# A change to a kernel

A Trainium2 kernel in Tile for eight cores. Each change is traced through the code before it is run; then its result is given, and at the end why.

## The inputs

From the reference program:

~~~python
D_MODEL = 2048
BATCH = 1
SEQ = 256
DEPTH = 2
MIX_WIDTH = D_MODEL
GLA_HEADS = 8
GLA_DV = (MIX_WIDTH // 2) // GLA_HEADS
GLA_DK = GLA_DV // 2
GLA_GATE_RANK = 16
GLA_GATE_TAU = 16.0
GLA_CHUNK = 64
SB_HEADS = 8
SB_DH = (MIX_WIDTH // 2) // SB_HEADS
SB_BLOCK = 128
D_FF = 4 * D_MODEL
EPS = 1e-6
COL_SIZES = (
    GLA_HEADS * GLA_DK,
    GLA_HEADS * GLA_DK,
    GLA_HEADS * GLA_DV,
    GLA_HEADS * GLA_DV,
    GLA_GATE_RANK,
    SB_HEADS * SB_DH,
    SB_HEADS * SB_DH,
    SB_HEADS * SB_DH,
)
D_IN = sum(COL_SIZES)
COL_SPLITS = tuple(int(v) for v in np.cumsum(COL_SIZES)[:-1])
kernel_name = "hybrid_gla_stickbreaking_parallel_heads"
_drawn_inputs = setup_float32
def setup_float32(seed: int = 0) -> dict:
    key = jax.random.key(0)
    ks = jax.random.split(key, 16)
    f32 = jnp.float32
    nrm = lambda k, shape, s: jax.random.normal(k, shape, f32) * s
    gain = lambda k, shape: 1.0 + 0.02 * jax.random.normal(k, shape, f32)
    return {
        "x": jax.random.normal(ks[0], (BATCH, SEQ, D_MODEL), f32),
        "attn_norm": gain(ks[1], (DEPTH, D_MODEL)),
        "w_in": nrm(ks[2], (DEPTH, D_MODEL, D_IN), D_MODEL ** -0.5),
        "w_gate_up": nrm(ks[3], (DEPTH, GLA_GATE_RANK, GLA_HEADS * GLA_DK), GLA_GATE_RANK ** -0.5),
        "b_gate": nrm(ks[4], (DEPTH, GLA_HEADS * GLA_DK), 0.1),
        "gla_out_norm": gain(ks[5], (DEPTH, GLA_DV)),
        "sb_q_norm": gain(ks[6], (DEPTH, SB_DH)),
        "sb_k_norm": gain(ks[7], (DEPTH, SB_DH)),
        "sb_out_norm": gain(ks[8], (DEPTH, SB_DH)),
        "w_o": nrm(ks[9], (DEPTH, MIX_WIDTH, D_MODEL), MIX_WIDTH ** -0.5),
        "mlp_norm": gain(ks[10], (DEPTH, D_MODEL)),
        "w_up": nrm(ks[11], (DEPTH, D_MODEL, D_FF), D_MODEL ** -0.5),
        "w_down": nrm(ks[12], (DEPTH, D_FF, D_MODEL), D_FF ** -0.5),
    }
def setup_float32(seed=0):
    import zlib
    import numpy as np
    out = dict(_drawn_inputs(seed))
    spreads = {}
    factors = {'b_gate': 2.973,
     'gla_out_norm': 6.064,
     'sb_q_norm': 7.746,
     'sb_k_norm': 8.0,
     'sb_out_norm': 3.82}
    for name, (base, spread) in spreads.items():
        noise = np.random.default_rng([zlib.crc32(name.encode()), seed]).standard_normal(out[name].shape)
        drawn = base * np.exp(spread * noise) if base else spread * noise
        out[name] = __import__('jax').numpy.asarray(drawn.astype(out[name].dtype))
    for name, factor in factors.items():
        out[name] = (out[name] * factor).astype(out[name].dtype)
    return out
def setup_inputs():
    return {k: jnp.asarray(v).astype(jnp.bfloat16) for k, v in setup_float32(0).items()}
~~~

## The kernel

This version passes the check below. Parts that the changes do not touch are left out, as marked.

~~~python
from contextlib import ExitStack
from concourse import bass, mybir
from concourse.replica_groups import get_cc_xor_peer_info
D, T, L = 2048, 256, 2
EPS = 1e-6
F32, BF, FH = mybir.dt.float32, mybir.dt.bfloat16, mybir.dt.float16
AF = mybir.ActivationFunctionType
ALU = mybir.AluOpType
GROUPS = [list(range(8))]
CORES = ("core_a", "core_b", "hbm")
H = 128
OWN = ("hbm", "core_a", "core_b")
def blk(r):
    return 4 * (r % 2) + r // 2
def rank_of(b):
    return 2 * (b % 4) + b // 4
def input_shard_spec():
    return {
        "x": (None, None, "hbm"),
        "attn_norm": (None, "hbm"),
        "w_in": (None, "hbm", None),
        "w_gate_up": (None, None, CORES),
        "b_gate": (None, CORES),
        "w_o": (None, None, OWN),
        "mlp_norm": (None, OWN),
        "w_up": (None, None, CORES),
        "w_down": (None, CORES, None),
    }
def kernel(tc, ins, outs):
    nc = tc.nc
    V, S, G, PE, SP = nc.vector, nc.scalar, nc.gpsimd, nc.tensor, nc.sync
    out = outs[0]
    with ExitStack() as es:
        cst = es.enter_context(tc.sbuf_pool(name="cst", bufs=1))
# ... lines 35 to 40 left out
        jp = nc.s_assert_within(SP.partition_id() >> 1, 0, 3, skip_runtime_bounds_check_because=own)
        par = nc.s_assert_within(V.partition_id() & 1, 0, 1, skip_runtime_bounds_check_because=own)
        chain, pending, held = [], [], []
        def sync_dep(d, on, why):
            tc.add_manual_dep(
                d.ins, on.ins.name,
                mybir.DependencyInfo(mybir.DependencyClass.Sync, mybir.DependencyReason.DATA),
                reason=why,
            )
        def wdma(o, i, depth, anchor=None):
            d = SP.dma_start(out=o, in_=i)
            if anchor is not None:
                sync_dep(d, anchor, "the static schedule")
            if len(chain) >= depth:
                sync_dep(d, chain[-depth], "throttle")
            while held:
                sync_dep(d, held.pop(), "behind an exchange")
            chain.append(d)
        def later(o, i, name=None):
            pending.append((o, i, name))
        xin = wp.tile([128, 2, D // 2], BF, name="xin", tag="wdn3")
        xown = act.tile([128, 2, 256], BF, name="xown", tag="x1_1")
        xr = ins["x"][0].rearrange("(h p) d -> p h d", p=128)
        for h in range(2):
            SP.dma_start(out=xin[:, h], in_=xr[:, h])
        g0r = cst.tile([8, 128], BF, name="g0r")
        S.dma_start(out=g0r[:], in_=ins["attn_norm"][0].rearrange("(a p) -> a p", p=128))
        lrw = [cst.tile([128, 8, 16], BF, name=f"lrw{l}") for l in range(L)]
        w1, w_o = [None, None], [None, None]
        wup = [[None] * 4, [None] * 4]
        wdn = [[None] * 4, [None] * 4]
        def small():
            gnb = cst.tile([128, 3, 2], BF, name="gnb")
            SP.dma_start(out=gnb[:, 0], in_=ins["mlp_norm"][0].rearrange("(a p) -> p a", p=128))
            SP.dma_start(out=gnb[:, 1], in_=ins["mlp_norm"][1].rearrange("(a p) -> p a", p=128))
            hnb = cst.tile([128, 4, 2], BF, name="hnb")
            for i, n in enumerate(("gla_out_norm", "sb_out_norm", "sb_q_norm", "sb_k_norm")):
                SP.dma_start(out=hnb[:, i], in_=ins[n].rearrange("l p -> p l"))
            bgb = cst.tile([128, 2, 64], BF, name="bgb")
            bgs = ins["b_gate"]
            SP.dma_start(out=bgb[:], in_=bgs[:, :].rearrange("(o l) f -> o l f", o=1).broadcast_to([128, 2, 64]))
            wgu = cst.tile([16, 2, 64], BF, name="wgu")
            SP.dma_start(out=wgu[:], in_=ins["w_gate_up"].rearrange("l r f -> r l f"))
            return gnb, hnb, bgb, wgu
        def load_w1(l):
            put = later if l else (lambda o, i, name: wdma(o, i, 4))
            w1[l] = wp.tile([128, 8, 1536], BF, name="w1")
            wi = ins["w_in"][l].rearrange("(a p) f -> p a f", p=128)
            put(lrw[l][:], wi[:, :, 3072:3088], f"lr{l}")
            def pair(name, dst, base):
                n = 4 if l else 8
                for k in range(0, 8, n):
                    put(w1[l][:, k:k + n, dst:dst + 256], wi[:, k:k + n, bass.ds(jp * 256 + base, 256)], f"{name}{l}")
            pair("sq", 0, 3088)
            pair("sk", 256, 4112)
            if not l:
                first.append(small())
            for e in range(2):
                for i in range(2):
                    put(w1[l][:, :, 512 + 128 * e + 64 * i:576 + 128 * e + 64 * i],
                        wi[:, :, bass.ds(jp * 128 + (512 * i + 64 * e), 64)], f"qk{l}")
            pair("g", 768, 2048)
            pair("v", 1024, 1024)
            pair("sv", 1280, 5136)
        def load_wo(l):
            w_o[l] = wp.tile([128, 16, 256], BF, name="wo")
            wo = ins["w_o"][l].rearrange("(a p) f -> p a f", p=128)
            for j in range(4):
                later(w_o[l][:, 4 * j:4 * j + 4], wo[:, 4 * j:4 * j + 4], f"wo{l}")
        def load_up(l, j):
            wu = ins["w_up"][l].rearrange("(a p) f -> p a f", p=128)
            t = wup[l][j] = wp.tile([128, 16, 256], BF, name="wup", tag=f"wup{j}")
            for q in range(4):
                later(t[:, 4 * q:4 * q + 4], wu[:, 4 * q:4 * q + 4, 256 * j:256 * j + 256], f"up{l}{j}")
        def load_dn(l, j):
            wd = ins["w_down"][l].rearrange("(a p) f -> p a f", p=128)
            t = wdn[l][j] = wp.tile([128, 8, 512], BF, name="wdn", tag=f"wdn{j}")
            for q in range(4):
                later(t[:, 2 * q:2 * q + 2], wd[:, 2 * q:2 * q + 2, 512 * j:512 * j + 512], f"dn{l}{j}")
        first = []
        load_w1(0)
        gnb, hnb, bgb, wgu = first[0]
        for h in range(2):
            SP.dma_start(out=xown[:, h], in_=xr[:, h, bass.ds(jp * 256, 256)])
        gob = cst.tile([128, 2], BF, name="gob")
        SP.dma_start(out=gob[:], in_=ins["attn_norm"][1, bass.ds(jp * 256, 256)].rearrange("(a p) -> p a", p=128))
        warm = cst.tile([128, 128], BF, name="warm")
        V.memset(warm[:], 0.0)
        epsc = cst.tile([128, 1], F32, name="epsc")
        V.memset(epsc[:], EPS)
        onesf = cst.tile([128, 128], F32, name="onesf")
        G.memset(onesf[:], 1.0)
        def tri(name, dt, pattern, base, cm, op, fill_in, fill_out):
            a = cst.tile([128, 128], F32, name=name + "f")
            G.memset(a[:], fill_in)
            G.affine_select(out=a[:], in_=a[:], pattern=pattern, compare_op=op, fill=fill_out, base=base, channel_multiplier=cm)
            if dt == F32:
                return a
            b = cst.tile([128, 128], dt, name=name)
            G.tensor_copy(b[:], a[:])
            return b
        up_ = [[1, 128]]
        identf = tri("identf", F32, up_, 0, -1, ALU.is_equal, 1.0, 0.0)
        identb = cst.tile([128, 128], BF, name="identb")
# ... lines 145 to 151 left out
        nones = cst.tile([128, 128], FH, name="nones")
        G.memset(nones[:], -1.0)
        omean = cst.tile([128, 128], BF, name="omean")
        G.memset(omean[:], 1.0 / 128.0)
        ocol = cst.tile([128, 1], BF, name="ocol")
        G.memset(ocol[:], 1.0)
        g0 = cst.tile([128, 8], F32, name="g0")
        gn = cst.tile([128, 3, 2], F32, name="gn")
        G.tensor_copy(gn[:, 0:2], gnb[:, 0:2])
        G.tensor_copy(gn[:, 2], gob[:])
        hn = cst.tile([128, 4, 2], F32, name="hn")
        G.tensor_copy(hn[:, 0:2], hnb[:, 0:2])
        G.tensor_scalar(hn[:, 2], hnb[:, 2], float(128 ** -0.5), None, ALU.mult)
        G.tensor_copy(hn[:, 3], hnb[:, 3])
        bg = cst.tile([128, 2, 64], F32, name="bg")
        G.tensor_copy(bg[:], bgb[:])
        yg = [act.tile([128, 8, 258], FH, name=f"yg{h}") for h in range(2)]
        yh = [act.tile([128, 8, H], FH, name=f"yh{h}") for h in range(2)]
        bo1 = [act.tile([128, 2, 3, H], FH, name=f"bo1{h}") for h in range(2)]
        bo2 = [act.tile([128, 2, 4, H], FH, name=f"bo2{h}") for h in range(2)]
        rc1 = [act.tile([128, 3, H], FH, name=f"rc1{h}") for h in range(2)]
        rc2 = [act.tile([128, 4, H], FH, name=f"rc2{h}") for h in range(2)]
        sx = act.tile([128, 2], F32, name="sx")
        rx = act.tile([128, 2], F32, name="rx")
        mg = [act.tile([128, 8, 2, H], FH, name=f"mg{h}") for h in range(2)]
        y1 = [act.tile([128, 8, 258], FH, name=f"y1{h}") for h in range(2)]
        dg = [act.tile([128, 8, 256], BF, name=f"dg{h}") for h in range(2)]
        xres = [act.tile([128, 2, H], F32, name=f"xres{h}") for h in range(2)]
        kk = [act.tile([64, H], F32, name=f"kk{h}") for h in range(2)]
        kh = [act.tile([128, H], FH, name=f"kh{h}") for h in range(2)]
        vv = [act.tile([128, 256], FH, name=f"vv{h}") for h in range(2)]
        Qp = [act.tile([128, H], BF, name=f"Qp{h}") for h in range(2)]
        Kp = [act.tile([128, 4, H], BF, name=f"Kp{h}") for h in range(2)]
        la = [act.tile([128, 128], F32, name=f"la{h}") for h in range(2)]
# ... lines 186 to 190 left out
        def pst(tag, shape, dt=F32, bufs=1):
            return ps.tile(shape, dt, name="ps_" + tag, tag=tag, bufs=bufs)
        class Sched:
            def __init__(self):
                self.t, self.pe, self.ev, self.mm, self.chains = 0.0, 0.0, {}, 0, []
                self.block, self.load, self.last = 0, 15.5, None
            def now(self):
                return self.t + self.pe
            def set(self, name, delay):
                self.ev[name] = self.now() + delay
            def add(self, gen):
                self.chains.append([gen, 0, lambda: 0.0, len(self.chains)])
            def run(self):
                while self.chains:
                    if self.block == 0 and pending and self.t >= self.load:
                        o, i, name = pending.pop(0)
                        print("VT pump", name, round(self.t+8.7,1), round(self.load+8.7,1)); wdma(o, i, 4, self.last)
                        cost = 0.8
                        self.load = max(self.load + cost, self.t + cost - 0.5)
                        self.ev[name] = self.load + 2.0 if not any(p[2] == name for p in pending) else 1e9
                        continue
                    best, soon = None, None
                    for c in self.chains:
                        r = c[2]()
                        if r is None:
                            continue
                        if r <= self.t and (best is None or (c[1], c[3]) < (best[1], best[3])):
                            best = c
                        if soon is None or r < soon:
                            soon = r
                    if best is None:
                        if self.block == 0 and pending:
                            soon = self.load if soon is None else min(soon, self.load)
                        assert soon is not None, "schedule is stuck"
                        if soon - self.t > 0.7 and self.t > 5.0:
                            pw = pst("t", [128, 128], F32, 2)
                            for _ in range(int((soon - self.t) * 0.45 / 0.107)):
                                PE.matmul(pw[:], warm[:], warm[:], start=True, stop=True)
                        self.t = soon
                        continue
                    self.pe = 0.0
                    try:
                        rank, cond = next(best[0])
                    except StopIteration:
                        self.chains.remove(best)
                        self.t += self.pe
                        continue
                    self.t += self.pe
                    self.pe = 0.0
                    best[1], best[2] = rank, cond
        sch = Sched()
        def after(rank, delay):
            t = sch.now() + delay
            return rank, lambda: t
        def wait(rank, *names):
            return rank, lambda: None if any(sch.ev.get(n, 1e9) == 1e9 for n in names) else max(sch.ev[n] for n in names)
        def slot(rank):
            return rank, lambda: 0.0 if sch.mm < 4 else None
        def mm(o, l_, r_, **kw):
            n = 1
            for s in r_.shape[1:]:
                n *= s
            sch.pe += max(n, 64) / (1950.0 if sch.t > 16 else 1200.0)
            sch.last = PE.matmul(o, l_, r_, **kw)
        def tr(o, i, ident):
            sch.pe += 128 / 1950.0
            sch.last = PE.transpose(o, i, ident)
        def bcast(h, dst, src, pat, kind, name, prod, delay):
            with tc.collective(replica_groups=GROUPS, shared_outs=[dst], sems=1, alternate_barrier_sems=True, stream=f"s{h}") as cc:
                (recv,) = cc.sems
                inc = cc.remote_dma_broadcast_einops(dst, src, remote_sem=recv, **{kind: pat})
                cc.wait_inc(recv, inc, acquire=[dst])
            sch.set(name, delay + 2.4); print("VT send", name, round(sch.now()+8.7,1))
            sch.load = max(sch.load, sch.now() + delay) + 1.5
            sch.block -= 1
            held.append(prod)
        def swap(stream, dst, src, name, delay):
            with tc.collective(replica_groups=GROUPS, shared_outs=[dst], sems=1, alternate_barrier_sems=True, stream=stream) as cc:
                (recv,) = cc.sems
                for arm in tc.SwitchCoreId([mybir.EngineType.Pool], n=128):
                    to = get_cc_xor_peer_info(arm.logical, 1, node_id_4=arm.node_id_4)
                    cc.remote_dma(dst, src(arm.logical & 1), remote_sem=recv, pid=to.peer_pid,
                                  routing_id=to.peer_routing_id, dma_engine_mask=to.peer_dma_mask)
                    inc = bin(to.peer_dma_mask).count("1")
                cc.wait_inc(recv, inc, acquire=[dst])
            sch.set(name, delay + 2.3); print("VT send", name, round(sch.now()+8.7,1))
            sch.load = max(sch.load, sch.now() + delay) + 0.4
        RT, RO, RP, RM = 0, 1, 2, 3
        def rms_a(ssq, power, name):
            ln = tmp.tile([128, 1], F32, name="ln")
            S.activation(ln[:], ssq, AF.Ln, bias=epsc[:], scale=1.0 / D)
            r = act.tile([128, 1], F32, name=name)
            S.activation(r[:], ln[:], AF.Exp, scale=power)
            dg_ = act.tile([128, 128], F32, name=name + "d", tag="rd" + name[-1])
            V.tensor_scalar(dg_[:], identf[:], r[:], None, ALU.mult)
            return r, dg_
        def rms_b(dg_, name):
            pr = pst("t", [128, 128], F32, 2)
            mm(pr[:], onesf[:], dg_[:], start=True, stop=True)
            sch.pe += 0.2
            rb = act.tile([128, 128], F32, name=name + "b", tag=("rb" if name[1] != "m" else "rn") + name[-1])
            V.tensor_copy(rb[:], pr[:])
            return rb
        def row_sum(src):
            ssq = tmp.tile([128, 1], F32, name="ssq")
            V.reduce_sum(ssq[:], src[:, :, 256:258].bitcast(BF), axis=mybir.AxisListType.XY)
            return ssq
        r_in, st, x1s = [None, None], [None, None], [None, None]
        def xload(h):
            if h == 0:
                pt = pst("t", [128, 8], BF, 2)
                tr(pt[:], g0r[:], identb[0:8, 0:8])
                V.tensor_copy(g0[:], pt[:])
            yield 0, lambda: 3.9 + 0.8 * h
            sq = tmp.tile([128, D // 2], BF, name="sqjunk", tag="part")
            S.activation(sq[:], xin[:, h], AF.Square, accum_out=sx[:, h:h + 1])
            for j in range(2):
                pt = pst("mm", [128, 4, 128], BF, 4)
                for i in range(4):
                    k = 4 * j + i
                    tr(pt[:, i], xin[:, h, 128 * k:128 * k + 128], identb[:])
                V.tensor_tensor(yh[h][:, 4 * j:4 * j + 4], pt[:], g0[:, 4 * j:4 * j + 4].unsqueeze(2).broadcast_to([128, 4, H]), ALU.mult)
                yield after(0, 0)
            sch.set(f"yh{h}0", 0.8)
            if h:
                load_wo(0)
                for j in range(4):
                    load_up(0, j)
                for j in range(4):
                    load_dn(0, j)
                swap("s0", rx[:], lambda b: sx[:], "rx", 1.0)
                yield wait(RT, "rx")
                ssq = tmp.tile([128, 2], F32, name="ssq2")
                V.tensor_tensor(ssq[:], sx[:], rx[:], ALU.add)
                for g in range(2):
                    r, dgm = rms_a(ssq[:, g:g + 1], -0.5, f"r0{g}")
                    r_in[g] = (r, dgm)
                yield after(RT, 1.0)
                for g in range(2):
                    r, dgm = r_in[g]
                    r_in[g] = (r, rms_b(dgm, f"r0{g}"))
                sch.set("rb0", 0.2)
            yield RM, lambda: 18.5
            pt = pst("t", [128, 2, 128], BF, 2)
            for i in range(2):
                tr(pt[:, i], xown[:, h, 128 * i:128 * i + 128], identb[:])
            V.tensor_copy(xres[h][:], pt[:])
        WEST = {"lr": 5.4, "sq": 7.0, "sk": 8.6, "qk": 12.4, "g": 13.9, "v": 15.4, "sv": 17.0}
        for n, t in WEST.items():
            sch.ev[f"{n}0"] = t
        def project(l, h):
            y = yh[h]
            if l:
                yield wait(RP, f"yg{h}{l}", "mg10")
                V.tensor_copy(y[:].rearrange("p (j a) t -> p j (a t)", j=4),
                              yg[h][:].rearrange("p (j b) f -> p j b f", b=2)[:, :, bass.ds(par, 1), 0:256])
                ssq = row_sum(yg[h])
                r, dgm = rms_a(ssq[:], -0.5, f"r1{h}")
                yield after(RP, 0.5)
            yield wait(RP, *([] if l else [f"yh{h}0"]), f"sq{l}")
            yield slot(RP)
            sch.mm += 1
            w = w1[l]
            p1 = pst("mm", [128, 2, 2, H], F32, 4)
            def heads(p, i, c, first):
                for e in range(2):
                    for k in range(8):
                        mm(p[:, e, i], w[:, k, c + 128 * e:c + 128 * e + 128], y[:, k], start=(first and e == 0 and k == 0), stop=(k == 7), skip_group_check=True)
                    if e == 0:
                        yield after(RP, 0)
            yield from heads(p1, 0, 0, True)
            yield wait(RP, f"sk{l}")
            yield from heads(p1, 1, 256, False)
            if l:
                rb = rms_b(dgm, f"r1{h}")
            else:
                yield wait(RP, "rb0")
                r, rb = r_in[h]
            rb4 = rb[:].unsqueeze(1).unsqueeze(1).broadcast_to([128, 2, 2, H])
            V.tensor_tensor(bo1[h][:, :, 0:2], p1[:], rb4, ALU.mult)
            sch.mm -= 1
            yield wait(RP, f"lr{l}")
            pl = pst("t", [16, H], F32, 2)
            for k in range(8):
# ... lines 375 to 377 left out
            swap(f"s{h}", rc1[h][:], lambda b: bo1[h][:, 1 - b], f"p1{h}{l}", 0.5)
            yield wait(RP, f"qk{l}")
            yield slot(RP)
            sch.mm += 1
            p2 = pst("mm", [128, 2, 2, H], F32, 4)
            yield from heads(p2, 0, 512, True)
            yield wait(RP, f"g{l}")
            yield from heads(p2, 1, 768, False)
            V.tensor_tensor(bo2[h][:, :, 0:2], p2[:], rb4, ALU.mult)
            sch.mm -= 1
            yield wait(RP, f"v{l}")
            yield slot(RP)
            sch.mm += 1
            p3 = pst("mm", [128, 2, 2, H], F32, 4)
            for i in range(2):
                if i:
                    yield wait(RP, f"sv{l}")
                for k in range(8):
                    mm(p3[:, i], y[:, k], w[:, k, 1024 + 256 * i:1280 + 256 * i], start=(k == 0 and i == 0), stop=(k == 7), skip_group_check=True)
# ... lines 397 to 404 left out
        def gla(l, h):
            nb = 1 + h
            yield wait(RT, f"p2{h}{l}", f"z{h}{l}", f"eq{h}{l}", *([f"gk{l}"] if h else []))
            eq, ek = eqs[h]
            K, psc = Kp[h], zss[h][:, 2:4]
            b2 = bo2[h][:, bass.ds(par, 1)]
            qs = tmp.tile([64, H], F32, name="qs")
# ... lines 412 to 425 left out
            sc = scs[h] = tmp.tile([128, 2, H], BF, name="sc")
# ... lines 427 to 429 left out
            gt = gts[h] = tmp.tile([128, H], F32, name="gt")
            V.tensor_tensor(gt[:], b2[:, :, 1], rc2[h][:, 1:2], ALU.add)
            sg = sgs[h] = tmp.tile([128, H], F32, name="sg")
# ... lines 433 to 435 left out
            if h == 0:
                e2 = tmp.tile([64, 1], F32, name="e2")
                V.tensor_tensor(e2[:], eq[:, 63:64], eq[:, 127:128], ALU.mult)
                V.scalar_tensor_tensor(Kp[1][0:64, 2, 0:64], kk[0][:, 0:64], e2[:], ek[:, 0:64], ALU.mult, ALU.mult)
                V.scalar_tensor_tensor(Kp[1][0:64, 2, 64:128], kk[0][:, 64:128], eq[:, 127:128], ek[:, 64:128], ALU.mult, ALU.mult)
                sch.set(f"gk{l}", 0)
            sch.set(f"sc{h}{l}", 0.6)
        def attn(l, h):
            nb = 1 + h
            yield wait(RT, f"p1{h}{l}", *([f"kh{l}"] if h else []))
            b1 = bo1[h][:, bass.ds(par, 1)]
            sqk = tmp.tile([128, 2, H], F32, name="sqk")
            V.tensor_tensor(sqk[:].unsqueeze(1), b1[:, :, 0:2], rc1[h][:, 0:2].unsqueeze(1), ALU.add)
            sq2 = tmp.tile([128, 2, H], BF, name="sq2")
            S.activation(sq2[:], sqk[:], AF.Square)
            lrs = tmp.tile([16, H], FH, name="lrs")
            V.tensor_tensor(lrs[:], b1[0:16, :, 2], rc1[h][0:16, 2:3], ALU.add)
# ... lines 453 to 457 left out
            rs = tmp.tile([128, 2, H], F32, name="rs")
            S.activation(rs[:], pss[:], AF.Ln, bias=epsc[:])
            S.activation(rs[:], rs[:], AF.Exp, scale=-0.5)
            zg = tmp.tile([128, 64], F32, name="zg")
            V.tensor_tensor(zg[:], pz_[:], bg[:, l], ALU.add)
            az = tmp.tile([128, 64], F32, name="az")
# ... lines 464 to 466 left out
            qh = tmp.tile([128, H], FH, name="qh")
# ... lines 468 to 477 left out
            sp = tmp.tile([128, 2, H], F32, name="sp")
# ... lines 479 to 481 left out
            sph = tmp.tile([128, 2, H], FH, name="sph")
# ... lines 483 to 491 left out
            eq = tmp.tile([64, H], F32, name="eq")
            ek = tmp.tile([64, H], F32, name="ek")
# ... lines 494 to 503 left out
            aw = tmp.tile([128, 2, H], FH, name="aw")
            S.activation(aw[:, 0:nb], pz[:, 0:nb], AF.Exp)
            yield after(RT, 0.3)
            yield wait(RT, f"sc{h}{l}")
            sc, gt, sg = scs[h], gts[h], sgs[h]
            po = zs[:, 0:2]
# ... lines 510 to 513 left out
            osq = tmp.tile([128, 2, H], BF, name="osq")
            S.activation(osq[:], po, AF.Square)
            pg = tmp.tile([128, H], F32, name="pg")
            V.scalar_tensor_tensor(pg[:], po[:, 0], hn[:, 0, l:l + 1], gt[:], ALU.mult, ALU.mult)
            yield after(RT, 0.6)
            sch.block += 1; print("VT blk", round(sch.now()+8.7,1))
            pso = pst("t", [128, 2, H], F32, 2)
            mm(pso[:], omean[:], osq[:], start=True, stop=True)
            ro = tmp.tile([128, 2, H], F32, name="ro", tag="rs")
            S.activation(ro[:], pso[:], AF.Ln, bias=epsc[:])
            V.scalar_tensor_tensor(ro[:, 0], sg[:], 2.0, ro[:, 0], ALU.mult, ALU.add)
            S.activation(ro[:], ro[:], AF.Exp, scale=-0.5)
            mx = tmp.tile([128, 2, H], FH, name="mx")
            V.tensor_tensor(mx[:, 0], pg[:], ro[:, 0], ALU.mult)
            last = V.scalar_tensor_tensor(mx[:, 1], po[:, 1], hn[:, 1, l:l + 1], ro[:, 1], ALU.mult, ALU.mult)
            bcast(h, mg[h][:], mx[:], "R p a f -> S p R a f", "repeat", f"mg{h}{l}", last, 2.0)
        def stats_send(h, x, gain, dst, name):
            sch.block += 1; print("VT blk", round(sch.now()+8.7,1))
            snd = tmp.tile([128, 258], FH, name="snd")
            xs = tmp.tile([128, 2, H], BF, name="xs")
            S.activation(xs[:], x[:], AF.Square)
            for a in range(2):
                V.tensor_scalar(snd[:, 128 * a:128 * a + 128], x[:, a], gain[:, a:a + 1], None, ALU.mult)
            yield after(RT, 1.0)
            pq = pst("t", [128, 1], F32, 2)
            for a in range(2):
                mm(pq[:], xs[:, a], ocol[:], start=(a == 0), stop=(a == 1))
            V.tensor_copy(snd[:, 256:257].bitcast(BF), pq[:])
            last = V.tensor_tensor(snd[:, 257:258].bitcast(BF), pq[:], snd[:, 256:257].bitcast(BF), ALU.subtract)
            bcast(h, dst[:], snd[:], "R p f -> S p R f", "repeat", name, last, 0.6)
        def outp(l, h):
            yield wait(RO, f"mg{h}{l}", f"wo{l}")
            yield slot(RO)
            sch.mm += 1
# ... lines 548 to 554 left out
            x1 = x1s[h] = act.tile([128, 2, H], F32, name=f"x1_{h}")
# ... lines 556 to 560 left out
        def mlpstat(l, h):
            yield wait(RT, f"y1{h}{l}")
            ssq = row_sum(y1[h])
            r, dgm = rms_a(ssq[:], -1.0, f"rm{h}")
            yield after(RT, 2.0)
            st[h] = (r, rms_b(dgm, f"rm{h}") if l == 0 else None)
            sch.set(f"st{h}{l}", 0.3)
        def mlp(l, h):
            yield wait(RM, f"y1{h}{l}")
            up = tmp.tile([128, 8, H], BF, name="up")
            for q in range(4):
                yield wait(RM, f"up{l}{q}")
                yield slot(RM)
                sch.mm += 1
# ... lines 575 to 584 left out
                rl = tmp.tile([128, 2, H], F32, name="rl")
# ... lines 586 to 589 left out
            if l == 0:
                pt = tmp.tile([128, 8, 256], BF, name="part")
                for j in range(8):
                    yield wait(RM, f"dn{l}{j // 2}")
                    yield slot(RM)
                    sch.mm += 1
                    if j == 7:
                        sch.block += 1; print("VT blk", round(sch.now()+8.7,1))
                    pm = pst("mm", [128, 256], F32, 4)
                    for m in range(2):
                        c = 256 * (j % 2) + 128 * m
                        for k in range(8):
                            mm(pm[:, 128 * m:128 * m + 128], wdn[l][j // 2][:, k, c:c + 128], up[:, k],
                               start=(k == 0 and m == 0), stop=(k == 7), skip_group_check=True)
                        if m == 0:
                            yield after(RM, 0)
# ... lines 606 to 615 left out
            for a in range(2):
                pt = tmp.tile([128, 8, 128], BF, name="partl", tag="part")
                for j in range(4):
                    yield wait(RM, f"dn{l}{j}")
                    yield slot(RM)
                    sch.mm += 1
                    pm = pst("mm", [128, 256], F32, 4)
                    w = wdn[l][j][:].rearrange("p k (s a f) -> p k s a f", s=2, a=2)
                    for k in range(8):
                        mm(pm[:], up[:, k], w[:, k, :, a], start=(k == 0), stop=(k == 7))
                        if k == 3:
                            yield after(RM, 0)
                    r0 = rank_of(2 * j)
                    last = (S.copy if j % 2 == 0 else V.tensor_copy)(pt[:, r0:r0 + 3:2], pm[:].rearrange("p (s f) -> p s f", s=2))
                    sch.mm -= 1
                    if j < 3:
                        yield after(RM, 0)
                sch.block += 1; print("VT blk", round(sch.now()+8.7,1))
                bcast(h, dgl(h, a), pt[:], "R p S f -> S p R f", "rearrange", f"dg{h}{l}{a}", last, 0.7)
                sch.add(fold_last(h, a))
                yield after(RM, 0)
        fgs = [None, None]
        def dgl(h, a):
            return dg[h][:].rearrange("p s f -> p (s f)")[:, 1024 * a:1024 * a + 1024].rearrange("p (s f) -> p s f", s=8)
        def fold_last(h, a):
            yield wait(RT, f"dg{h}1{a}", f"st{h}1")
            yield slot(RT)
            sch.mm += 1
            pf = pst("mm", [128, 128], F32, 4)
            for i in range(8):
                mm(pf[:], identb[:], dgl(h, a)[:, i], start=(i == 0), stop=(i == 7))
            px = pst("t", [128, 128], F32, 2)
            tr(px[:], x1s[h][:, a], identf[:])
            xt = tmp.tile([128, 128], F32, name="xt", tag="gt")
            S.copy(xt[:], px[:])
            fo = tmp.tile([128, 128], BF, name="fo")
            last = V.scalar_tensor_tensor(fo[:], pf[:], st[h][0][:], xt[:], ALU.mult, ALU.add)
            sch.mm -= 1
            if a == 0:
                fgs[h] = act.tile([128, 2, 8, 128], BF, name=f"fg{h}", tag=f"mg{h}")
            fg = fgs[h][:, a]
            sch.block += 1; print("VT blk", round(sch.now()+8.7,1))
            bcast(h, fg, fo[:], "R p f -> S p R f", "repeat", f"fg{h}{a}", last, 0.6)
            dst = out[0, 128 * h:128 * h + 128, :].rearrange("p (b j a f) -> p b j a f", b=2, j=4, a=2)
            src = fg.rearrange("p (j b) f -> p b j f", b=2)
            for b in range(2):
                SP.dma_start(out=dst[:, b, :, a], in_=src[:, b])
        def fold(l, h):
            yield wait(RT, f"dg{h}{l}", f"st{h}{l}")
            yield slot(RT)
            sch.mm += 1
# ... lines 667 to 670 left out
            if l == 0:
                t = tmp.tile([128, 2, H], F32, name="x2t", tag="rl")
                V.tensor_tensor(t[:], pf[:].rearrange("p (a t) -> p a t", a=2),
                                st[h][1][:].unsqueeze(1).broadcast_to([128, 2, H]), ALU.mult)
                V.tensor_tensor(xres[h][:], t[:], x1[:], ALU.add)
                sch.mm -= 1
                yield from stats_send(h, xres[h], gn[:, 2], yg[h], f"yg{h}1")
        for h in range(2):
            sch.add(xload(h))
        for l in range(L):
            for h in range(2):
                sch.add(project(l, h))
                sch.add(attn(l, h))
# ... lines 684 to 690 left out
~~~

## The check

Each version is built for the chip and then run in the instruction-level simulator with its race detector on. The run must end, and the outputs must be finite and agree with the reference within bounds. A version can fail by a data race, a semaphore race, a deadlock, NaN or inf, wrong values, a read of memory that it has not written, or a refusal by the build. The simulator fills memory that was never written with NaN and refuses most reads of bytes that still belong to an earlier tile. Tile gives a tile its slot at its first write; tiles of one tag take their slots in the order in which the code first writes them, while other ready work may be reordered; a deadlock over slots is found when the kernel is built.

## Change 1, to the kernel above

~~~diff
--- before.py
+++ after.py
@@ -56,8 +56,11 @@
             while held:
                 sync_dep(d, held.pop(), "behind an exchange")
             chain.append(d)
-        def later(o, i, name=None):
-            pending.append((o, i, name))
+        def later(o, i, name):
+            n = 1
+            for d in o.shape[1:]:
+                n *= d
+            pending.append((o, i, name, n * (1 if o.shape[-1] >= 256 else 2) * 0.79 / 1024))
         xin = wp.tile([128, 2, D // 2], BF, name="xin", tag="wdn3")
         xown = act.tile([128, 2, 256], BF, name="xown", tag="x1_1")
         xr = ins["x"][0].rearrange("(h p) d -> p h d", p=128)
@@ -71,37 +74,40 @@
         wdn = [[None] * 4, [None] * 4]
         def small():
             gnb = cst.tile([128, 3, 2], BF, name="gnb")
-            SP.dma_start(out=gnb[:, 0], in_=ins["mlp_norm"][0].rearrange("(a p) -> p a", p=128))
-            SP.dma_start(out=gnb[:, 1], in_=ins["mlp_norm"][1].rearrange("(a p) -> p a", p=128))
             hnb = cst.tile([128, 4, 2], BF, name="hnb")
+            bgb = cst.tile([128, 2, 64], BF, name="bgb")
+            wgu = cst.tile([16, 2, 64], BF, name="wgu")
+            gob = cst.tile([128, 2], BF, name="gob")
+            S.dma_start(out=wgu[:], in_=ins["w_gate_up"].rearrange("l r f -> r l f"))
+            bgs = ins["b_gate"]
+            later(bgb[:], bgs[:, :].rearrange("(o l) f -> o l f", o=1).broadcast_to([128, 2, 64]), "small")
             for i, n in enumerate(("gla_out_norm", "sb_out_norm", "sb_q_norm", "sb_k_norm")):
-                SP.dma_start(out=hnb[:, i], in_=ins[n].rearrange("l p -> p l"))
-            bgb = cst.tile([128, 2, 64], BF, name="bgb")
-            bgs = ins["b_gate"]
-            SP.dma_start(out=bgb[:], in_=bgs[:, :].rearrange("(o l) f -> o l f", o=1).broadcast_to([128, 2, 64]))
-            wgu = cst.tile([16, 2, 64], BF, name="wgu")
-            SP.dma_start(out=wgu[:], in_=ins["w_gate_up"].rearrange("l r f -> r l f"))
-            return gnb, hnb, bgb, wgu
+                later(hnb[:, i], ins[n].rearrange("l p -> p l"), "small")
+            later(gnb[:, 0], ins["mlp_norm"][0].rearrange("(a p) -> p a", p=128), "small")
+            later(gnb[:, 1], ins["mlp_norm"][1].rearrange("(a p) -> p a", p=128), "small")
+            for h in range(2):
+                later(xown[:, h], xr[:, h, bass.ds(jp * 256, 256)], "small")
+            later(gob[:], ins["attn_norm"][1, bass.ds(jp * 256, 256)].rearrange("(a p) -> p a", p=128), "small")
+            return gnb, hnb, bgb, wgu, gob
         def load_w1(l):
-            put = later if l else (lambda o, i, name: wdma(o, i, 4))
+            put = later if l else (lambda o, i, name: SP.dma_start(out=o, in_=i))
             w1[l] = wp.tile([128, 8, 1536], BF, name="w1")
             wi = ins["w_in"][l].rearrange("(a p) f -> p a f", p=128)
             put(lrw[l][:], wi[:, :, 3072:3088], f"lr{l}")
-            def pair(name, dst, base):
-                n = 4 if l else 8
+            def pair(put, name, dst, base, width=256):
+                n = 4
                 for k in range(0, 8, n):
-                    put(w1[l][:, k:k + n, dst:dst + 256], wi[:, k:k + n, bass.ds(jp * 256 + base, 256)], f"{name}{l}")
-            pair("sq", 0, 3088)
-            pair("sk", 256, 4112)
-            if not l:
-                first.append(small())
+                    put(w1[l][:, k:k + n, dst:dst + width], wi[:, k:k + n, bass.ds(jp * width + base, width)], f"{name}{l}")
+            pair(put, "sq", 0, 3088)
+            pair(put, "sk", 256, 4112)
             for e in range(2):
                 for i in range(2):
-                    put(w1[l][:, :, 512 + 128 * e + 64 * i:576 + 128 * e + 64 * i],
-                        wi[:, :, bass.ds(jp * 128 + (512 * i + 64 * e), 64)], f"qk{l}")
-            pair("g", 768, 2048)
-            pair("v", 1024, 1024)
-            pair("sv", 1280, 5136)
+                    later(w1[l][:, :, 512 + 128 * e + 64 * i:576 + 128 * e + 64 * i],
+                          wi[:, :, bass.ds(jp * 128 + (512 * i + 64 * e), 64)], f"qk{l}")
+            put = later
+            pair(later, "g", 768, 2048)
+            pair(later, "v", 1024, 1024)
+            pair(later, "sv", 1280, 5136)
         def load_wo(l):
             w_o[l] = wp.tile([128, 16, 256], BF, name="wo")
             wo = ins["w_o"][l].rearrange("(a p) f -> p a f", p=128)
@@ -117,13 +123,13 @@
             t = wdn[l][j] = wp.tile([128, 8, 512], BF, name="wdn", tag=f"wdn{j}")
             for q in range(4):
                 later(t[:, 2 * q:2 * q + 2], wd[:, 2 * q:2 * q + 2, 512 * j:512 * j + 512], f"dn{l}{j}")
-        first = []
         load_w1(0)
-        gnb, hnb, bgb, wgu = first[0]
-        for h in range(2):
-            SP.dma_start(out=xown[:, h], in_=xr[:, h, bass.ds(jp * 256, 256)])
-        gob = cst.tile([128, 2], BF, name="gob")
-        SP.dma_start(out=gob[:], in_=ins["attn_norm"][1, bass.ds(jp * 256, 256)].rearrange("(a p) -> p a", p=128))
+        gnb, hnb, bgb, wgu, gob = small()
+        load_wo(0)
+        for j in range(4):
+            load_up(0, j)
+        for j in range(4):
+            load_dn(0, j)
         warm = cst.tile([128, 128], BF, name="warm")
         V.memset(warm[:], 0.0)
         epsc = cst.tile([128, 1], F32, name="epsc")
@@ -157,14 +163,15 @@
         G.memset(ocol[:], 1.0)
         g0 = cst.tile([128, 8], F32, name="g0")
         gn = cst.tile([128, 3, 2], F32, name="gn")
-        G.tensor_copy(gn[:, 0:2], gnb[:, 0:2])
-        G.tensor_copy(gn[:, 2], gob[:])
         hn = cst.tile([128, 4, 2], F32, name="hn")
-        G.tensor_copy(hn[:, 0:2], hnb[:, 0:2])
-        G.tensor_scalar(hn[:, 2], hnb[:, 2], float(128 ** -0.5), None, ALU.mult)
-        G.tensor_copy(hn[:, 3], hnb[:, 3])
         bg = cst.tile([128, 2, 64], F32, name="bg")
-        G.tensor_copy(bg[:], bgb[:])
+        def small_copies():
+            G.tensor_copy(bg[:], bgb[:])
+            G.tensor_scalar(hn[:, 2], hnb[:, 2], float(128 ** -0.5), None, ALU.mult)
+            G.tensor_copy(hn[:, 3], hnb[:, 3])
+            G.tensor_copy(hn[:, 0:2], hnb[:, 0:2])
+            G.tensor_copy(gn[:, 0:2], gnb[:, 0:2])
+            G.tensor_copy(gn[:, 2], gob[:])
         yg = [act.tile([128, 8, 258], FH, name=f"yg{h}") for h in range(2)]
         yh = [act.tile([128, 8, H], FH, name=f"yh{h}") for h in range(2)]
         bo1 = [act.tile([128, 2, 3, H], FH, name=f"bo1{h}") for h in range(2)]
@@ -193,21 +200,23 @@
         class Sched:
             def __init__(self):
                 self.t, self.pe, self.ev, self.mm, self.chains = 0.0, 0.0, {}, 0, []
-                self.block, self.load, self.last = 0, 15.5, None
+                self.block, self.q, self.last = 0, 6.9, None
             def now(self):
                 return self.t + self.pe
             def set(self, name, delay):
                 self.ev[name] = self.now() + delay
             def add(self, gen):
                 self.chains.append([gen, 0, lambda: 0.0, len(self.chains)])
+            def dma(self, at, cost, lag):
+                self.q = max(self.q, at) + cost
+                return self.q + lag
             def run(self):
                 while self.chains:
-                    if self.block == 0 and pending and self.t >= self.load:
-                        o, i, name = pending.pop(0)
-                        print("VT pump", name, round(self.t+8.7,1), round(self.load+8.7,1)); wdma(o, i, 4, self.last)
-                        cost = 0.8
-                        self.load = max(self.load + cost, self.t + cost - 0.5)
-                        self.ev[name] = self.load + 2.0 if not any(p[2] == name for p in pending) else 1e9
+                    if self.block == 0 and pending and self.t >= self.q - 1.6:
+                        o, i, name, cost = pending.pop(0)
+                        print('VW', name, round(self.t+8.7,2), round(self.q+8.7,2)); wdma(o, i, 6, self.last)
+                        done = self.dma(self.t + 1.3, cost, 0.95)
+                        self.ev[name] = done if not any(p[2] == name for p in pending) else 1e9
                         continue
                     best, soon = None, None
                     for c in self.chains:
@@ -220,7 +229,7 @@
                             soon = r
                     if best is None:
                         if self.block == 0 and pending:
-                            soon = self.load if soon is None else min(soon, self.load)
+                            soon = self.q - 1.6 if soon is None else min(soon, self.q - 1.6)
                         assert soon is not None, "schedule is stuck"
                         if soon - self.t > 0.7 and self.t > 5.0:
                             pw = pst("t", [128, 128], F32, 2)
@@ -251,17 +260,20 @@
             for s in r_.shape[1:]:
                 n *= s
             sch.pe += max(n, 64) / (1950.0 if sch.t > 16 else 1200.0)
-            sch.last = PE.matmul(o, l_, r_, **kw)
+            sch.last = PE.matmul(o, l_, r_, **kw); print('VP', round(sch.now()-sch.pe*0+8.7,2), sch.last.ins.name)
         def tr(o, i, ident):
             sch.pe += 128 / 1950.0
-            sch.last = PE.transpose(o, i, ident)
+            sch.last = PE.transpose(o, i, ident); print('VP', round(sch.now()+8.7,2), sch.last.ins.name)
         def bcast(h, dst, src, pat, kind, name, prod, delay):
             with tc.collective(replica_groups=GROUPS, shared_outs=[dst], sems=1, alternate_barrier_sems=True, stream=f"s{h}") as cc:
                 (recv,) = cc.sems
                 inc = cc.remote_dma_broadcast_einops(dst, src, remote_sem=recv, **{kind: pat})
                 cc.wait_inc(recv, inc, acquire=[dst])
-            sch.set(name, delay + 2.4); print("VT send", name, round(sch.now()+8.7,1))
-            sch.load = max(sch.load, sch.now() + delay) + 1.5
+            n = 1
+            for d in src.shape[1:]:
+                n *= d
+            cost = 1.47 * n / (2048 if kind == "rearrange" else 256)
+            sch.ev[name] = (lambda r: (print('VX', name, round(sch.now()+8.7,2), round(r+8.7,2)), r)[1])(sch.dma(sch.now() + delay + 1.3, cost, 0.4))
             sch.block -= 1
             held.append(prod)
         def swap(stream, dst, src, name, delay):
@@ -273,8 +285,7 @@
                                   routing_id=to.peer_routing_id, dma_engine_mask=to.peer_dma_mask)
                     inc = bin(to.peer_dma_mask).count("1")
                 cc.wait_inc(recv, inc, acquire=[dst])
-            sch.set(name, delay + 2.3); print("VT send", name, round(sch.now()+8.7,1))
-            sch.load = max(sch.load, sch.now() + delay) + 0.4
+            sch.ev[name] = (lambda r: (print('VX', name, round(sch.now()+8.7,2), round(r+8.7,2)), r)[1])(sch.dma(sch.now() + delay + 1.3, 0.3, 0.4))
         RT, RO, RP, RM = 0, 1, 2, 3
         def rms_a(ssq, power, name):
             ln = tmp.tile([128, 1], F32, name="ln")
@@ -303,7 +314,7 @@
                 V.tensor_copy(g0[:], pt[:])
             yield 0, lambda: 3.9 + 0.8 * h
             sq = tmp.tile([128, D // 2], BF, name="sqjunk", tag="part")
-            S.activation(sq[:], xin[:, h], AF.Square, accum_out=sx[:, h:h + 1])
+            sqa = S.activation(sq[:], xin[:, h], AF.Square, accum_out=sx[:, h:h + 1])
             for j in range(2):
                 pt = pst("mm", [128, 4, 128], BF, 4)
                 for i in range(4):
@@ -313,12 +324,9 @@
                 yield after(0, 0)
             sch.set(f"yh{h}0", 0.8)
             if h:
-                load_wo(0)
-                for j in range(4):
-                    load_up(0, j)
-                for j in range(4):
-                    load_dn(0, j)
-                swap("s0", rx[:], lambda b: sx[:], "rx", 1.0)
+                swap("s0", rx[:], lambda b: sx[:], "rx", 0.5)
+                sch.block -= 1
+                held.append(sqa)
                 yield wait(RT, "rx")
                 ssq = tmp.tile([128, 2], F32, name="ssq2")
                 V.tensor_tensor(ssq[:], sx[:], rx[:], ALU.add)
@@ -330,12 +338,16 @@
                     r, dgm = r_in[g]
                     r_in[g] = (r, rms_b(dgm, f"r0{g}"))
                 sch.set("rb0", 0.2)
-            yield RM, lambda: 18.5
+            if h == 0:
+                yield wait(RT, "small")
+                small_copies()
+                sch.set("smc", 0.6)
+            yield wait(RM, "smc")
             pt = pst("t", [128, 2, 128], BF, 2)
             for i in range(2):
                 tr(pt[:, i], xown[:, h, 128 * i:128 * i + 128], identb[:])
             V.tensor_copy(xres[h][:], pt[:])
-        WEST = {"lr": 5.4, "sq": 7.0, "sk": 8.6, "qk": 12.4, "g": 13.9, "v": 15.4, "sv": 17.0}
+        WEST = {"lr": 4.1, "sq": 6.2, "sk": 7.8}
         for n, t in WEST.items():
             sch.ev[f"{n}0"] = t
         def project(l, h):
@@ -442,7 +454,7 @@
             sch.set(f"sc{h}{l}", 0.6)
         def attn(l, h):
             nb = 1 + h
-            yield wait(RT, f"p1{h}{l}", *([f"kh{l}"] if h else []))
+            yield wait(RT, f"p1{h}{l}", *([f"kh{l}"] if h else []), *([] if l else ["smc"]))
             b1 = bo1[h][:, bass.ds(par, 1)]
             sqk = tmp.tile([128, 2, H], F32, name="sqk")
             V.tensor_tensor(sqk[:].unsqueeze(1), b1[:, :, 0:2], rc1[h][:, 0:2].unsqueeze(1), ALU.add)
@@ -516,7 +528,7 @@
             pg = tmp.tile([128, H], F32, name="pg")
             V.scalar_tensor_tensor(pg[:], po[:, 0], hn[:, 0, l:l + 1], gt[:], ALU.mult, ALU.mult)
             yield after(RT, 0.6)
-            sch.block += 1; print("VT blk", round(sch.now()+8.7,1))
+            sch.block += 1
             pso = pst("t", [128, 2, H], F32, 2)
             mm(pso[:], omean[:], osq[:], start=True, stop=True)
             ro = tmp.tile([128, 2, H], F32, name="ro", tag="rs")
@@ -528,7 +540,7 @@
             last = V.scalar_tensor_tensor(mx[:, 1], po[:, 1], hn[:, 1, l:l + 1], ro[:, 1], ALU.mult, ALU.mult)
             bcast(h, mg[h][:], mx[:], "R p a f -> S p R a f", "repeat", f"mg{h}{l}", last, 2.0)
         def stats_send(h, x, gain, dst, name):
-            sch.block += 1; print("VT blk", round(sch.now()+8.7,1))
+            sch.block += 1
             snd = tmp.tile([128, 258], FH, name="snd")
             xs = tmp.tile([128, 2, H], BF, name="xs")
             S.activation(xs[:], x[:], AF.Square)
@@ -594,7 +606,7 @@
                     yield slot(RM)
                     sch.mm += 1
                     if j == 7:
-                        sch.block += 1; print("VT blk", round(sch.now()+8.7,1))
+                        sch.block += 1
                     pm = pst("mm", [128, 256], F32, 4)
                     for m in range(2):
                         c = 256 * (j % 2) + 128 * m
@@ -630,7 +642,7 @@
                     sch.mm -= 1
                     if j < 3:
                         yield after(RM, 0)
-                sch.block += 1; print("VT blk", round(sch.now()+8.7,1))
+                sch.block += 1
                 bcast(h, dgl(h, a), pt[:], "R p S f -> S p R f", "rearrange", f"dg{h}{l}{a}", last, 0.7)
                 sch.add(fold_last(h, a))
                 yield after(RM, 0)
@@ -654,7 +666,7 @@
             if a == 0:
                 fgs[h] = act.tile([128, 2, 8, 128], BF, name=f"fg{h}", tag=f"mg{h}")
             fg = fgs[h][:, a]
-            sch.block += 1; print("VT blk", round(sch.now()+8.7,1))
+            sch.block += 1
             bcast(h, fg, fo[:], "R p f -> S p R f", "repeat", f"fg{h}{a}", last, 0.6)
             dst = out[0, 128 * h:128 * h + 128, :].rearrange("p (b j a f) -> p b j a f", b=2, j=4, a=2)
             src = fg.rearrange("p (j b) f -> p b j f", b=2)
@@ -677,6 +689,7 @@
                 yield from stats_send(h, xres[h], gn[:, 2], yg[h], f"yg{h}1")
         for h in range(2):
             sch.add(xload(h))
+        sch.block = 1
         for l in range(L):
             for h in range(2):
                 sch.add(project(l, h))
~~~

### Trace

1. The diff, hunk by hunk.
 - `later` now stores a 4-tuple with a cost taken from `o.shape`; `name` is mandatory.
 - `small()` queues bgb, hnb, gnb, xown and gob under "small", sends wgu on `S`, and returns gob too.
 - `load_w1(0)`: lr, sq and sk go straight to SP; qk, g, v and sv go to `pending`. `pair` takes `put` and n=4.
 - wo, up and dn of layer 0 are queued before the constants rather than in `xload`.
 - The casts to gn, hn and bg move into `small_copies()`.
 - `Sched`: `load` becomes `q`; new method `dma`; throttle 6; prints in `mm` and `tr`.
 - `bcast` and `swap` set their event from `sch.dma`.
 - `xload`: keeps `sqa`, lowers `block`, waits "small", copies, sets "smc"; the xres step waits "smc". `WEST` loses qk, g, v, sv.
 - `attn` of layer 0 also waits "smc". Several prints go. `sch.block = 1` before the run.

2. Python names. The pump unpacks `o, i, name, cost = pending.pop(0)`; every `later` call shown passes three arguments. `any(p[2] == name ...)` still indexes the name. `load_w1` assigns `put` twice in its own scope, and `pair` has its own parameter, so neither shadows badly. Remaining uses of `sch.load`: the printed pump, idle branch, `bcast` and `swap` have all been rewritten. `first` is gone together with its only append. Lines 684 to 690 are left out, so calls there cannot be checked.

3. Does anything read gnb, hnb, bgb or gob before their DMA is traced? Queue order is four qk, two g, two v, two sv, then "small": bgb, four hnb, two gnb, two xown, gob, ten entries. For the first nine, `any(p[2] == name ...)` is true and the event is 1e9, which `wait` treats as absent. The tenth sets the real time. `yield wait(RT, "small")` then `small_copies()` is therefore traced after all ten writes. That settles the sources.

4. Readers of bg, hn and gn. `attn` reads bg in `V.tensor_tensor(zg[:], pz_[:], bg[:, l], ALU.add)`, and for l=0 begins with `wait(RT, ..., "smc")`, set right after the copies. `gla` waits `z{h}{l}`, apparently set in left-out attn lines; no printed gla line reads hn. `stats_send` with `gn` comes after `outp` or `fold`, which wait on mg or dg, results of attn. Layer 1 attn follows layer 0's chain. wgu has a direct DMA in `small()`, ahead of the run. All writers come first.

5. xres. It was written at t=18.5; now it waits for smc at rank RM, the lowest. Could `outp(0,h)` run before it? `outp` waits `mg{h}0`, set at least delay 2.0 + 1.3 + 1.47 + 0.4 = 5.17 after the attn send, and attn itself began after smc. The xload chains have index 0 and 1, so among RM they are chosen first. In these microseconds the scheduler would have to find rank 0 to 2 work without any gap; attn yields such as `after(RT, 0.6)`, and the exchange latency, leave gaps once the projections are out. Not proven to the line, since outp and attn are partly left out, but the margin is wide.

6. Shared tags. xin has tag "wdn3", and `load_dn(0,3)` now calls `wp.tile` before xin is read. The slot goes to wdn3 at its first write, a pumped DMA. The pump needs `self.block == 0`; block is 1 until `xload(1)` passes its swap. By then xload(1) has traced its two transposes groups and its square; xload(0), same rank 0 with the lower index and an earlier 3.9 start, has finished its loop too. dn03 is also last in the queue. xown, tag "x1_1", is written by the pump and read in xload's xres step; `x1` for h=1 is written in `outp`, later by step 5. Both tags keep their order.

7. Can the scheduler stop with "schedule is stuck"? At the start, block=1, but xload has timed conditions (3.9 and 4.7) and project waits sq0=6.2, so `soon` exists. After the swap, block 0 with pending gives `soon = self.q - 1.6`. When that is reached, `self.t >= self.q - 1.6` pumps one. Each later block raise is followed by timed yields or straight code up to `bcast`, which lowers it: in attn no yield at all, in stats_send `after(RT, 1.0)`, in the last-layer mlp and in `fold_last` none. In the layer 0 mlp the raise at j=7 comes after `wait(RM, dn..)`; the lowering lies in left-out lines, unchanged. The first block's only lowering is in `if h:`, executed once. It balances to 0.

8. PSUM slots. Two project chains hold p1 (tag mm, 4 buffers) while "rb0" or "qk0" is outstanding; xload's `pst("mm", ...)` is read before its next yield, needing one more: at most 3 of 4. Tag "t" tiles in xload, rms_b, stats_send and the warm block finish without a yield between write and read on printed lines; those in attn's omitted lines cannot be judged.

9. Waits on queues. Direct SP loads have no producer except fresh tiles. A pumped DMA waits `self.last` (PE), `chain[-6]` once there are six, and what is in `held` (`sqa` first, later the producers that `bcast` appends), all traced earlier. `sqa` is the instruction of the h=1 square on ScalarE, and `held` drains at the first pumped DMA. Pool's copies wait on SP DMAs, themselves waiting on earlier work. Each of these edges points backward in the trace, so they alone make no cycle; waits for slots are apart from this. Completion order across DMA engines is not FIFO, as the Trainium skill's DMA page states, but readers here wait through Tile's tracked dependencies rather than on the guessed times: `WEST` and `dma` shape the order of tracing and the number of `warm` matmuls.

10. Legality. Pool copies touch SBUF tiles only. wgu on ScalarE's queue is a plain load without a cast or register. `jp` belongs to SP, and every slice using it is issued by `SP.dma_start`. The pieces n=4 cover k 0-3 and 4-7, width 256, with `jp * width + base` equal to the old offset. Destinations 512 to 767 for qk are as before.

11. Collectives. rx remains first on s0; p1 follows because `rb0` needs rx. All cores run one traced order. Streams and dst tiles are unaltered, and only modelled times differ.

12. Weighing: no certain fault is found. The riskiest access is the read of bg and hn in layer 0 attn, closed by the added "smc" wait; next is xres, resting on step 5's margin and on hidden lines. Retimed interleaving of PSUM and tmp slots is the residual danger, a possible build-time deadlock. The forecast is a pass.

Verdict before the run: it passes the check (chance of passing: 80 in 100).

### Result

The version passed the check.

## Why change 1 passed

A near version read memory that it had not written, or went out of bounds:

~~~text
concourse.bass_interp.WorkerFailure: Worker process crashed during simulation: 1 (exit code 1), 4 (exit code 1), 7 (exit code 1), 8 (exit code 1)
Worker 1 raised RuntimeError: Attempt to read data for sbuf tensor bg_185 (id: 44) accessed memory that's uninitialized
(The other workers' errors are in this exception's `raised`, and on stderr.)
~~~

From that version to this one:

~~~diff
--- before.py
+++ after.py
@@ -339,7 +339,9 @@
                     r_in[g] = (r, rms_b(dgm, f"r0{g}"))
                 sch.set("rb0", 0.2)
-            yield wait(RM, "small")
             if h == 0:
+                yield wait(RT, "small")
                 small_copies()
+                sch.set("smc", 0.6)
+            yield wait(RM, "smc")
             pt = pst("t", [128, 2, 128], BF, 2)
             for i in range(2):
@@ -453,5 +455,5 @@
         def attn(l, h):
             nb = 1 + h
-            yield wait(RT, f"p1{h}{l}", *([f"kh{l}"] if h else []))
+            yield wait(RT, f"p1{h}{l}", *([f"kh{l}"] if h else []), *([] if l else ["smc"]))
             b1 = bo1[h][:, bass.ds(par, 1)]
             sqk = tmp.tile([128, 2, H], F32, name="sqk")
~~~

Most fragile is layer 0's `attn`, which reads `bg` in `V.tensor_tensor(zg[:], pz_[:], bg[:, l], ALU.add)`. The cast filling `bg` now stands in `small_copies()`, called inside the `xload(0)` generator, so the Python scheduler decides whether writer or reader is traced first. Tile derives dependencies from that order; a read traced before its write gets no wait for it.

The near version had `yield wait(RM, "small")` before the copies, and its `attn` waited at rank RT only on the `p1` exchange and, for h = 1, on `kh0`. Nothing made that `attn` chain wait for the copies, and RM is the lowest rank. The simulator reported `sbuf tensor bg_185` read while uninitialized; the message names no instruction, and the `zg` add is the only reader of `bg` among the printed lines.

The passing version raises the copies to RT, sets "smc" straight after `small_copies()`, and adds `*([] if l else ["smc"])` to `attn`'s wait. An unset event counts as 1e9 and makes `wait` return None, so no layer 0 `attn` line is traced before the casts. "small" becomes real only when its tenth entry is pumped, so the casts follow their source DMAs too.

The rule comes from the code's scheduler and Tile's trace-order dependencies; the near version's message and the repair that passed bear it out.

On a chip. No chip run of this version is shown, and a pass in the simulator leaves that open.

The trace in hindsight. Step 4 decided it: it named the `zg` read of `bg` and the "smc" wait that precedes it. Step 3 supplied the other half, the ten "small" entries (1 + 4 + 2 + 2 + 1).

In step 8's `"rb0" or "qk0" is outstanding`, the `rb0` half is true and the `qk0` half is false: p1 is held across the `sk` and `rb0` waits, and `sch.mm -= 1` follows its read before `yield wait(RP, f"qk{l}")`, with p2 not yet taken.

Step 5's margin for `xres` is partly a guess about gaps in the schedule. Steps 2, 4, 5, 7 and 8 lean on left-out lines. The pass settles, for the simulator, the doubts over `xres` order, PSUM slots and a build deadlock.

To carry over. When constant casts move from straight-line setup into a scheduled generator, check that every chain reading them waits on an event set after the casts are traced; an event for the DMAs alone, awaited by another chain, does not order the readers.
